# A change to a kernel

A Trainium2 kernel in raw Bass for eight cores. Each change is traced through the code before it is run; then its result is given, and at the end why.

## The inputs

From the reference program:

~~~python
D_MODEL = 2048
BATCH = 1
SEQ = 512
DEPTH = 1
CHUNK = 64
Q_BLOCK = 128
HEAD_DIM = 128
N_HEADS = D_MODEL // HEAD_DIM
A_HEADS = N_HEADS // 4
A_SUB = HEAD_DIM // 2
B_HEADS = N_HEADS // 2
B_KV_HEADS = B_HEADS // 4
WINDOW = 128
W_CHUNKS = WINDOW // CHUNK
C_HEADS = N_HEADS - A_HEADS - B_HEADS
IDX_HEADS = 8
IDX_DIM = 64
TOPK_MAX = 256
NUM_BUCKETS = 32
MAX_DISTANCE = 128
D_FF = 5632
CONV_W = 3
EPS = 1e-6
A_Q = A_HEADS * 2 * A_SUB
A_V = A_HEADS * HEAD_DIM
B_Q = B_HEADS * HEAD_DIM
B_KV = B_KV_HEADS * HEAD_DIM
C_Q = C_HEADS * HEAD_DIM
C_KV = HEAD_DIM
C_IQ = IDX_HEADS * IDX_DIM
IN_SIZES = (A_Q, A_Q, A_V, B_Q, B_KV, B_KV, C_Q, C_KV, C_KV, C_IQ, IDX_DIM, IDX_HEADS)
SPLIT_POINTS = tuple(int(s) for s in np.cumsum(IN_SIZES)[:-1])
D_IN = int(sum(IN_SIZES))
kernel_name = 'hybrid_parallel_heads_chunk_causal_encoder'
_drawn_inputs = setup_inputs
def setup_inputs(seed: int = 0) -> dict:
    key = jax.random.key(seed)
    ks = jax.random.split(key, 24)
    def nrm(k, shape, s):
        return jax.random.normal(k, shape, jnp.float32) * s
    def gain(k, shape):
        return 1.0 + 0.05 * jax.random.normal(k, shape, jnp.float32)
    return {
        'x': nrm(ks[0], (BATCH, SEQ, D_MODEL), 1.0),
        'rel_bias': nrm(ks[1], (NUM_BUCKETS, N_HEADS), 0.3),
        'norm1_g': gain(ks[2], (DEPTH, D_MODEL)),
        'w_in': nrm(ks[3], (DEPTH, D_MODEL, D_IN), D_MODEL ** -0.5),
        'a_q_norm': gain(ks[4], (DEPTH, A_SUB)),
        'a_k_norm': gain(ks[5], (DEPTH, A_SUB)),
        'a_lambda_q1': nrm(ks[6], (DEPTH, A_SUB), 0.1),
        'a_lambda_k1': nrm(ks[7], (DEPTH, A_SUB), 0.1),
        'a_lambda_q2': nrm(ks[8], (DEPTH, A_SUB), 0.1),
        'a_lambda_k2': nrm(ks[9], (DEPTH, A_SUB), 0.1),
        'a_subln': gain(ks[10], (DEPTH, HEAD_DIM)),
        'b_q_norm': gain(ks[11], (DEPTH, HEAD_DIM)),
        'b_k_norm': gain(ks[12], (DEPTH, HEAD_DIM)),
        'b_sinks': nrm(ks[13], (DEPTH, B_HEADS), 0.5),
        'c_q_norm': gain(ks[14], (DEPTH, HEAD_DIM)),
        'c_k_norm': gain(ks[15], (DEPTH, HEAD_DIM)),
        'w_out': nrm(ks[16], (DEPTH, D_MODEL, D_MODEL), D_MODEL ** -0.5),
        'norm2_g': gain(ks[17], (DEPTH, D_MODEL)),
        'w_up': nrm(ks[18], (DEPTH, D_MODEL, 2 * D_FF), D_MODEL ** -0.5),
        'conv_w': nrm(ks[19], (DEPTH, CONV_W, D_FF), CONV_W ** -0.5),
        'conv_b': nrm(ks[20], (DEPTH, D_FF), 0.02),
        'w_down': nrm(ks[21], (DEPTH, D_FF, D_MODEL), D_FF ** -0.5),
    }
def setup_inputs(seed=0):
    import zlib
    import numpy as np
    out = dict(_drawn_inputs(seed))
    spreads = {}
    factors = {'a_q_norm': 2.92,
     'a_lambda_q1': 157.688,
     'a_lambda_k2': 135.146,
     'b_q_norm': 8.0,
     'b_k_norm': 8.0,
     'b_sinks': 8.0,
     'c_q_norm': 8.0,
     'c_k_norm': 8.0,
     'conv_b': 5.46,
     'a_subln': 3.111,
     'a_lambda_k1': 5.055}
    for name, (base, spread) in spreads.items():
        noise = np.random.default_rng([zlib.crc32(name.encode()), seed]).standard_normal(out[name].shape)
        drawn = base * np.exp(spread * noise) if base else spread * noise
        out[name] = __import__('jax').numpy.asarray(drawn.astype(out[name].dtype))
    for name, factor in factors.items():
        out[name] = (out[name] * factor).astype(out[name].dtype)
    return out
~~~

## The kernel

This version passes the check below. Parts that the changes do not touch are left out, as marked.

~~~python
import math
import numpy as np
import concourse.bass as bass
from concourse import mybir
F32 = mybir.dt.float32
F32R = mybir.dt.float32r
ALU = mybir.AluOpType
ACT = mybir.ActivationFunctionType
AX = mybir.AxisListType
CORES = 8
P = 128
SEQ, D = 512, 2048
CHUNK = 64
HD = 128
A_SUB = HD // 2
IDX_HEADS, IDX_DIM = 8, 64
TOPK = 128
BUCKETS = 32
D_FF = 5632
EPS = 1e-6
LAM_INIT = 0.8 - 0.6 * math.exp(0.0)
HIDDEN = -1e30
TAKEN = -(2.0 ** 127)
CONV_W = 3
OWN = SEQ // CORES
ROWS = OWN + CONV_W - 1
TT = SEQ // P
KT = D // P
BLK = 512
COLS = D // BLK
HEADS = D // HD
SUPER = D_FF // BLK
FT = D_FF // P
BIAS_SPAN = 640
B_KEYS = 256
B_SLOT = SEQ - B_KEYS
MAX_DISTANCE = 128
FAR = (SEQ - ROWS + 1 - MAX_DISTANCE) // 4 * 4
B_NEAR = SEQ - 3 * CHUNK
W_IN_BLOCKS = [
    ("ckv", [(3584, 128), (4352, 72), (3712, 128)], (0, 1, 2, 3)),
    ("iq", [(3840, 512)], None),
    ("ak", [(512, 512)], (0, 1, 2, 3)),
    ("aq", [(0, 512)], None),
    ("cq", [(3072, 512)], None),
    ("bkv", [(2560, 512)], (2, 3)),
    ("bq0", [(1536, 512)], None),
    ("bq1", [(2048, 512)], None),
    ("xv", [], None),
    ("av", [(1024, 512)], None),
]
BLOCK = {name: b for b, (name, _, _) in enumerate(W_IN_BLOCKS)}
NORMS = {"ckv": (1, 128), "ak": (8, 64), "bkv": (2, 128), "aq": (8, 64), "cq": (4, 128), "bq0": (4, 128), "bq1": (4, 128)}
G1, G2, PA_Q, PA_K, PB_Q, PB_K, PC_Q, PC_K, PA_SUB, N_PARAMS = 0, 16, 32, 33, 34, 35, 36, 37, 38, 39
GAIN = {"ckv": PC_K, "ak": PA_K, "bkv": PB_K, "aq": PA_Q, "cq": PC_Q, "bq0": PB_Q, "bq1": PB_Q}
Q_HEADS = {"aq": 0, "cq": 12, "bq0": 4, "bq1": 8}
K_PIECES = {"ckv": 1, "ak": 4, "bkv": 2}
HEAD_ORDER = [0, 1, 2, 3, 12, 13, 14, 15, 4, 5, 6, 7, 8, 9, 10, 11]
GROUPS = [HEAD_ORDER[4 * g:4 * g + 4] for g in range(4)]
OUT_GROUPS = [1, 0, 2, 3]
OUT_TILES = [(GROUPS[g][0] + 2 * j, c) for g in OUT_GROUPS[:2] for c in range(COLS) for j in range(2)]
OUT_COLS_AT = len(OUT_TILES)
OUT_TILES += [(GROUPS[g][0] + 2 * j, c) for c in range(COLS) for g in OUT_GROUPS[2:] for j in range(2)]
OUT_COL_TILES = (len(OUT_TILES) - OUT_COLS_AT) // COLS
PAIRS = KT // 2
IN_TILES = PAIRS * len(W_IN_BLOCKS)
CKV_FIRST = 2
IN_ORDER = [(BLOCK["ckv"], j) for j in range(CKV_FIRST)]
for j in range(PAIRS):
    IN_ORDER += [(BLOCK["iq"], j)] + [(BLOCK["ckv"], j + CKV_FIRST)] * (j + CKV_FIRST < PAIRS)
for name in ("aq", "ak", "bkv", "cq", "bq0", "bq1"):
    IN_ORDER += [(BLOCK[name], j) for j in range(PAIRS)]
for j in range(PAIRS):
    IN_ORDER += [(BLOCK["xv"], j), (BLOCK["av"], j)]
TILE_NO = {(W_IN_BLOCKS[b][0], j): i for i, (b, j) in enumerate(IN_ORDER)}
LAST_OF = {b: TILE_NO[name, PAIRS - 1] for name, b in BLOCK.items()}
EVAC_ORDER = sorted(LAST_OF, key=LAST_OF.get)
Q_BANK = {"iq": 7, "aq": 0}
ROW_BLOCKS = {"cq": (0, 7), "bq0": (1, 2), "bq1": (7, 3)}
WIDE_BLOCKS = [BLOCK[name] for name in ROW_BLOCKS]
NARROW = [BLOCK[name] for name in ("iq", "ak", "aq", "bkv")]
XV_BANKS, MIXED_X_RING, AV_BANK = (0, 1), 3, 3
OUT_BANKS, OUT_HALO = (0, 1, 7, 3), 2
UP_BANKS, GATE_BANKS = (7, 2), (0, 1)
XV_AT = TILE_NO["xv", 0]
OUT_AT = IN_TILES
UP_AT = OUT_AT + len(OUT_TILES)
DOWN_AT = UP_AT + 2 * PAIRS * SUPER
DOWN_PAIRS = FT // 2
TILES = DOWN_AT + COLS * DOWN_PAIRS
OUT_PARTS = [(c, slice(c * BLK, (c + 1) * BLK)) for c in range(COLS - 1)]
OUT_PARTS += [(COLS - 1, slice(n, n + BLK // 2)) for n in (D - BLK, D - BLK // 2)]
HI_RING = 5
AHEAD = HI_RING - 1
SOFT_RING, PT_RING, OT_RING = 4, 2, 3
SQ_RING = 8
COL_GROUPS = 4
B_HALF_END = TILE_NO["bkv", PAIRS // 2 - 1] + 1
KEYS_END = LAST_OF[BLOCK["bkv"]] + 1
WIDE_FROM = KEYS_END
HALO = ROWS - OWN
INDEX_END, XQ_BEGIN, A_KEYS_END, C_END, C_SOFT_END, NAT_END, SOFT_END = 32, 37, 50, 62, 65, 54, 73
SPARE_END, MIX_END, A_END = 62, 90, 90
def group_of(f):
    return "a" if f < 4 else "b" if f < 12 else "c"
def width(i):
    return sum(n for _, n in W_IN_BLOCKS[IN_ORDER[i][0]][1]) if i < IN_TILES else BLK
def parts_of(i):
    return 4 if i < IN_TILES and W_IN_BLOCKS[IN_ORDER[i][0]][2] else 2
def program_steps():
    beside = [[] for _ in range(4 * (TILES + 8))]
    def put(at, *new):
        beside[int(4 * at + 1e-6)] += new
    put(4.25, ("bias_copy",))
    for part, at in enumerate((1.25, 3, 6.75, 10)):
        put(at, ("sumsq", part))
    put(11, ("ss",))
    put(12.75, ("rstd1q",))
    put(15.75, ("lam",))
    for name, norm, root, scale, turn, apart in (("ckv", 17, 18.5, 20, 23.5, 0.25), ("ak", 32, 33.75, 36, 38.25, 0.5), ("bkv", 40, 41.5, 44.5, 51.5, 1)):
        b = BLOCK[name]
        for n, t in enumerate(W_IN_BLOCKS[b][2]):
            put(norm + apart * n, ("knorm", b, t))
            put(scale + apart * n, ("kscale", b, t))
        put(root, ("kroot", b))
        for j in range(K_PIECES[name]):
            put(turn + apart * j, ("kturn", b, j))
    put(18, ("iw",))
    for name, norm, scale, turn in (("aq", 27.25, 28.25, 29.25), ("cq", 51.25, 53.25, 55), ("bq0", 58.5, 61, 63), ("bq1", 65.5, 66.75, 67.5)):
        b = BLOCK[name]
        if name in ROW_BLOCKS:
            put(LAST_OF[b] + (1 if name == "bq1" else 1.75), ("evac", b))
        put(norm, ("qnorm", b))
        put(scale, ("qscale", b))
        put(turn, ("qturn", b))
    put(20, ("iqturn",))
    put(22.25, ("ikturn",))
    for h in range(IDX_HEADS):
        put(24.25 + 0.25 * h, ("index", h))
    for r in range(TOPK // 8):
        put(26.5 + 0.3 * r, ("topk", r))
    put(33, ("hide",))
    for n, load, parts in ((0, B_HALF_END, (38, 39)), (1, B_HALF_END, (40, 41)), (2, 44.5, (49, 50)), (3, 48.75, (54, 55)),
                           (4, 58, (63,)), (5, SPARE_END + 0.25, (65.5,))):
        put(load, ("bias_load", n))
        for part, at in enumerate(parts):
            put(at, ("bias_mask", n, part))
    slots = [42, 44, 46, 48, 49.75, 51, 52.25, 56, 57.5, 59, 60.5, 62, 63.25, 63.75, 65, 66, 66.75, 68, 68.75, 69.25, 70, 70.5,
             71.25, MIX_END - 1.75]
    in_slot = GROUPS[0] + [None] * 3 + GROUPS[1] + [None] * 2 + HEAD_ORDER[8:] + [None] * 3
    in_slot = [HEAD_ORDER.index(f) if f is not None else None for f in in_slot]
    for s, at in enumerate(slots):
        for kind, back in (("soft", 1), ("turn", 2), ("scores", 0)):
            if s >= back and in_slot[s - back] is not None:
                put(at, (kind, in_slot[s - back]))
        turned = in_slot[s - 3] if s >= 3 else None
        if turned is not None and turned > 4 and turned % 4 == 3:
            put(at, ("mix", turned // 4))
    put(38.5, ("xq",))
    put(KEYS_END + 0.5, ("pad",))
    for k in range(KT):
        at = XV_AT + k // 2 * 2 + 0.5 * (k % 2)
        put(at - 1, ("xhalf", k))
        put(at + 0.5, ("mixedx", k))
    put(XV_AT, ("probs",))
    put(OUT_AT + 0.5, ("alast",))
    put(OUT_AT + 0.5, ("aones",))
    put(OUT_AT + 1, ("asquare",))
    put(OUT_AT + 2, ("asum",))
    put(OUT_AT + 4, ("aspread",))
    put(OUT_AT + 5, ("ascale",))
    put(MIX_END, ("resid",))
    for c in range(COLS):
        at = OUT_AT + OUT_COLS_AT + OUT_COL_TILES * (c + 1)
        turn = at + 3.25 if c < COLS - 1 else at + 2
        put(at + 1.75, ("osquare", c))
        put(turn, ("xturn", c))
        put(turn + 0.25, ("xgain", c))
    put(UP_AT + 1, ("ohalo",))
    put(UP_AT + 4, ("root2",))
    put(UP_AT + 4, ("hturn",))
    put(UP_AT + 4.5, ("hsum",))
    put(UP_AT + 7, ("dup",))
    put(UP_AT + 7.5, ("root2h",))
    put(UP_AT + 8.5, ("flag",))
    for s in range(SUPER):
        at = UP_AT + 2 * PAIRS * (s + 1)
        put(at + 1.25, ("gturn", s))
        put(at + 2, ("conv", s))
        put(at + 3, ("uturn", s))
        put(at + 4, ("gelu", s))
        put(at + 4.5, ("gate", s))
    for n, (c, _) in enumerate(OUT_PARTS):
        at = DOWN_AT + DOWN_PAIRS * (c + 1)
        put(at + 1.5 if c < COLS - 1 else at - 0.25, ("dfold", n))
    def prepared(i):
        if i >= KEYS_END:
            return []
        if i < IN_TILES and IN_ORDER[i][0] == BLOCK["ckv"]:
            j = IN_ORDER[i][1]
            if j == 0:
                return [("xsplit", 0), ("split", 0), ("xsplit", 1)]
            return [("xsplit", 2 * j), ("xsplit", 2 * j + 1), ("split", i)]
        return [("split", i)]
    steps = [("bias_rows",)]
    for i in range(AHEAD):
        steps += prepared(i)
    for i in range(TILES):
        if i + AHEAD < TILES:
            steps += prepared(i + AHEAD)
        for q in range(4):
            if parts_of(i) == 4:
                steps.append(("mm", i, q))
            elif q % 2 == 0:
                steps.append(("mm", i, q // 2))
            if q == 3:
                if i < XV_AT and IN_ORDER[i][1] == PAIRS - 1 and W_IN_BLOCKS[IN_ORDER[i][0]][0] not in ROW_BLOCKS:
                    steps.append(("evac", IN_ORDER[i][0]))
                elif OUT_AT + OUT_COLS_AT <= i < UP_AT and (i - OUT_AT - OUT_COLS_AT) % OUT_COL_TILES == OUT_COL_TILES - 1:
                    steps.append(("oevac", (i - OUT_AT - OUT_COLS_AT) // OUT_COL_TILES))
                elif UP_AT <= i < DOWN_AT and (i - UP_AT) % (2 * PAIRS) == PAIRS - 1:
                    steps.append(("uevac", (i - UP_AT) // 16))
                elif UP_AT <= i < DOWN_AT and (i - UP_AT) % (2 * PAIRS) == 2 * PAIRS - 1:
                    steps.append(("gevac", (i - UP_AT) // 16))
                elif i >= DOWN_AT and (i - DOWN_AT) % DOWN_PAIRS == DOWN_PAIRS - 1:
                    steps.append(("devac", (i - DOWN_AT) // DOWN_PAIRS))
            steps += beside[4 * i + q]
    return steps
def shared_uses(steps):
    uses, former, at = {}, {}, 0
    banks = [4, 5, 6]
    one = {"ss", "rstd1q", "iw", "kturn", "ikturn", "qturn", "index", "turn", "asum", "aspread", "mix", "xturn", "hturn", "hsum", "dup", "gturn", "uturn", "dfold"}
    for s in steps:
        need = 1 if s[0] in one else 2 if s[0] in ("bias_rows", "iqturn") else 0
        if s[0] == "scores":
            need = 2 if group_of(HEAD_ORDER[s[1]]) == "a" else 1
        for part in range(need):
            b = banks[at % len(banks)]
            uses.setdefault(s, []).append((b, former.get(b), at + 1))
            former[b] = (s, part)
            at += 1
    return uses
def trunk_kernel(nc, xT, xq, w_ckv, w_in, w_q, x_and_v, w_out, w_up, w_down, par_in, conv_in, lam_in, sinks_in, far_in, rel_bias, one_hot,
                 mask_ac, row_flag, out):
    steps = program_steps()
    uses = shared_uses(steps)
    assert uses[("ss",)][0][1] is None
    nth, seen = {}, {}
    for s in steps:
        nth[s] = seen[s[0]] = seen.get(s[0], 0) + 1
    soft_no, count = [], 0
    for f in HEAD_ORDER:
        soft_no.append(count)
        count += 2 if group_of(f) == "a" else 1
    k_norms = [BLOCK[n] for n in ("ckv", "ak", "bkv")]
    q_norms = [BLOCK[n] for n in Q_HEADS]
    evacs_before, total = {}, 0
    for b in EVAC_ORDER:
        tiles = W_IN_BLOCKS[b][2]
        evacs_before[b] = total
        total += len(tiles) if tiles else 1
    full_before, total = [], 0
    for _, _, tiles in W_IN_BLOCKS:
        full_before.append(total)
        total += len(tiles) - 1 if tiles else 0
    normed_by, total = {}, 0
    for b in k_norms:
        total += len(W_IN_BLOCKS[b][2])
        normed_by[b] = total
    at = (nc.sbuf_base + 63) // 64 * 64
    def place(nbytes):
        nonlocal at
        start = at
        at += (nbytes + 31) // 32 * 32
        assert at <= nc.sbuf_usable_end, (at, nc.sbuf_usable_end)
        return start
    def tensor(name, shape, dt, offset):
        return nc.alloc_sbuf_tensor_at(name, [P, *shape], dt, offset=offset)
    TILE = 2 * BLK * 4
    acts_at = place(2 * KT * SEQ * 4)
    hi_at = place(HI_RING * TILE)
    KEYS_SIZE = 26624
    keys_at = place(KEYS_SIZE)
    EARLY_SIZE = (TT * BLK + 2 * SEQ) * 4
    early_at = place(EARLY_SIZE)
    rows_at = place((HEADS + PT_RING * 4) * ROWS * 4 + SEQ * 4)
    natq_at = place(BLK * 4)
    late_at = place(2 * OT_RING * 4 * ROWS * 4)
    pick = tensor("pick", [HALO], F32, place(32))
    ident = tensor("ident", [P], F32, place(P * 4))
    fold = tensor("fold", [P], F32, place(P * 4))
    reverse = tensor("reverse", [ROWS], F32, place(ROWS * 4))
    flip = tensor("flip", [ROWS], F32, place(ROWS * 4))
    ones = tensor("ones", [1], F32, place(32))
    share = tensor("share", [P // COL_GROUPS], F32, place(P // COL_GROUPS * 4))
    minus_half = tensor("minus_half", [32], F32, place(128))
    par = tensor("par", [N_PARAMS], F32, place(N_PARAMS * 4))
    kmask_at = place(SEQ * 4)
    kmask_ac = tensor("kmask_ac", [SEQ], F32, kmask_at)
    conv_par = tensor("conv_par", [FT, 4], F32, kmask_at)
    def column(name, n):
        return tensor(name, [n], F32, place(4 * n))
    ss_x, mean_sq, rstd1, rstd1q, iw = column("ss_x", 4), column("mean_sq", 32), column("rstd1", 4), column("rstd1q", 1), column("iw", 8)
    k_ss, k_rstd, q_ss, q_rstd = column("k_ss", 32), column("k_rstd", 32), column("q_ss", 8), column("q_rstd", 8)
    top8, neg_max, row_sum = column("top8", 8), column("neg_max", 8), column("row_sum", 8)
    sink_exp, inv_sum, sinks, neg_sinks = column("sink_exp", 8), column("inv_sum", 8), column("sinks", 8), column("neg_sinks", 8)
    ratio = column("ratio", 8)
    far_bias = column("far_bias", HEADS)
    lam_sum, lam_exp, neg_lam = column("lam_sum", 2), column("lam_exp", 2), column("neg_lam", 2)
    ss2, ss2_sum, rstd2, flag = column("ss2", 4), column("ss2_sum", 1), column("rstd2", 1), column("flag", 1)
    rstd2g, rstd2_dup, halo_ss = column("rstd2g", 1), column("rstd2_dup", 1), column("halo_ss", 1)
    ring = (nc.sbuf_usable_end - at) // TILE
    raw_at = place(ring * TILE)
    QUARTER, LO_AT = KT * P * 4, KT * SEQ * 4
    HALF_K = KT // 2
    acts_hi = tensor("acts_hi", [2, TT, HALF_K, P], F32R, acts_at)
    acts_lo = tensor("acts_lo", [2, TT, HALF_K, P], F32R, acts_at + LO_AT)
    x_raw = tensor("x_raw", [2, TT, HALF_K, P], F32, acts_at + LO_AT)
    def all_quarters(acts, k, n=1):
        half, first = divmod(k, HALF_K)
        return acts[:, half, :, first, :] if n == 1 else acts[:, half, :, first:first + n, :]
    def quarter(acts, t, k):
        return acts[:, k // HALF_K, t, k % HALF_K, :]
    def both_halves(first, then, half):
        return [acts_at + n * LO_AT + half * LO_AT // 2 + q * QUARTER // 2 for n in range(2) for q in range(first, then)]
    halves = both_halves(2, 3, 0)
    bias = [tensor(f"bias{n}", [2, SEQ], F32, a) for n, a in enumerate(halves)]
    bias_b = [tensor(f"bias_b{n}", [4, B_KEYS], F32, a) for n, a in enumerate((halves[0], raw_at))]
    soft = [tensor(f"soft{n}", [SOFT_RING // 2, SEQ], F32, a + QUARTER // 2) for n, a in enumerate(halves)]
    soft_b = tensor("soft_b", [SOFT_RING, B_KEYS], F32, halves[0] + QUARTER // 2)
    def slots(start, end):
        return [start + n * TILE for n in range((end - start) // TILE)]
    X2_AT = early_at + 4096 - KT * ROWS * 4
    assert X2_AT >= keys_at + 24576 and early_at == keys_at + KEYS_SIZE
    late_slot = slots(late_at, late_at + 2 * OT_RING * 4 * ROWS * 4)
    ring_slots = slots(raw_at, raw_at + ring * TILE)
    half_ends = [TILE_NO["ak", PAIRS // 2 * (half + 1) - 1] + 1 for half in range(2)]
    gated_from = {keys_at + n * TILE: UP_AT + 16 * 4 * n + 16 for n in range(3)}
    SPARE = ring_slots[0]
    wide_places = [(half_ends[half], a, TILES) for half in range(2) for a in both_halves(0, 1, half)]
    wide_places += [(KEYS_END, hi_at + n * TILE, TILES) for n in (1, 3)]
    wide_places += [(KEYS_END + 1, a, TILES) for a in both_halves(2, 3, 1)]
    wide_places += [(end, a, min(gated_from.get(b, TILES) for b in (a, a + TILE))) for end, a in ((A_KEYS_END, keys_at), (A_END, keys_at + 2 * TILE))]
    wide_places += [(C_SOFT_END, halves[1], TILES), (SOFT_END, halves[0], TILES)]
    single_places = [(INDEX_END, early_at + 2 * TILE, TILES), (NAT_END, early_at + TILE, TILES), (C_END, keys_at + 4 * TILE, TILES),
                     (MIX_END, keys_at + 5 * TILE, TILES), (SOFT_END, SPARE, TILES), (UP_AT, hi_at, TILES)]
    qT = tensor("qT", [HEADS, ROWS], F32, rows_at)
    pT_at = rows_at + HEADS * ROWS * 4
    MIX = 2 * 4 * ROWS * 4
    mixed = [tensor(f"mixed{n}", [2, 4, ROWS], F32, a) for n, a in enumerate((late_at + KT * ROWS * 4, pT_at))]
    assert 2 * OT_RING * 4 * ROWS * 4 >= KT * ROWS * 4 + MIX and PT_RING * 4 * ROWS * 4 >= MIX
    iq_stack = tensor("iq_stack", [IDX_HEADS, ROWS], F32R, pT_at)
    selection = tensor("selection", [SEQ], F32, pT_at + PT_RING * 4 * ROWS * 4)
    squares_first = tensor("squares_first", [BLK], F32, pT_at)
    squares_then = tensor("squares_then", [BLK], F32, pT_at + PT_RING * 4 * ROWS * 4)
    resid = tensor("resid", [D], F32, rows_at)
    kT_a = tensor("kT_a", [4, SEQ], F32, keys_at)
    MIXED_X_AT = keys_at + 8192 + TT * 4 * ROWS * 4
    assert MIXED_X_AT + MIXED_X_RING * 4 * ROWS * 4 <= keys_at + 16384
    mixed_a = tensor("mixed_a", [TT, 4, ROWS], F32, keys_at + 8192)
    probs_hi = tensor("probs_hi", [TT, 4, ROWS], F32R, late_at)
    probs_lo = tensor("probs_lo", [TT, 4, ROWS], F32R, keys_at + 8192)
    x_hi = tensor("x_hi", [2, TT, P], F32R, early_at)
    mixed_x = tensor("mixed_x", [MIXED_X_RING, 4 * ROWS], F32, MIXED_X_AT)
    a_squares = tensor("a_squares", [4 * ROWS], F32, MIXED_X_AT)
# ... lines 366 to 387 left out
    PAD = HALO * (COLS - 1)
# ... lines 389 to 399 left out
    def take(i, address, done, landing):
        slot_of.append(address)
        wait_of.append(done)
        landing_of.append(landing)
        used[address] = used.get(address, 0) + (landing == address)
        use_of.append(used[landing])
    for i in range(WIDE_FROM):
        address, done = free[i]
        take(i, address, done, address)
        if address not in late_slot or len(free) <= XQ_BEGIN:
            free.append((address, i + 1))
    left = {a: done for a, done in free[WIDE_FROM:] if a in ring_slots}
    wide_places += [(max(left[a], left[a + TILE]), a, TILES) for a in ring_slots[1::2]]
    single_places.append((left[SPARE], SPARE, SPARE_END))
    for i in range(WIDE_FROM, TILES, 2):
        double = min(p for p in wide_places if i + 2 <= p[2])
# ... lines 416 to 421 left out
        else:
            done, address, end = double
            apart = i + 2 == TILES
            for n in range(2):
                take(i + n, address + n * TILE, done, address + n * TILE * apart)
            wide_places.remove(double)
            wide_places.append((i + 2, address, end))
    w_raw = {a: tensor(f"w_raw{n}", [2, BLK], F32, a) for n, a in enumerate(used)}
    w_two = {a: tensor(f"w_two{n}", [4, BLK], F32, a) for n, a in enumerate(sorted({p[1] for p in wide_places}))}
    def tile_of(i):
        first = 2 * (slot_of[i] != landing_of[i])
        wide = i >= WIDE_FROM and landing_of[i] in landing_of[i - 1:i] + landing_of[i + 1:i + 2]
        return w_two[landing_of[i]][:, first:first + 2, :] if wide else w_raw[slot_of[i]][:]
    split_slots = list(dict.fromkeys(slot_of[:KEYS_END] + slot_of[XV_AT:OUT_AT:2]))
    w_lo = {a: tensor(f"w_lo{n}", [2, BLK], F32R, a) for n, a in enumerate(split_slots)}
    bank = [nc.alloc_psum_tensor(f"bank{b}", [P, BLK], F32) for b in range(8)]
    bias_dram = nc.dram_tensor("bias_dram", (HEADS, BIAS_SPAN), F32, kind="Internal").ap()
    def sem(name):
        return nc.alloc_semaphore(name)
# ... lines 441 to 454 left out
    hi_ready, lo_ready, pair_done, in_full, in_evac, shared_full = (sem("hi_ready"), sem("lo_ready"), sem("pair_done"), sem("in_full"),
                                                                   sem("in_evac"), sem("shared_full"))
# ... lines 457 to 476 left out
    def emptied(step, part):
# ... lines 478 to 482 left out
        if kind == "iqturn":
            return iq_ready, part + 1
        if kind == "turn" and step[1] < 4:
            return a_turned, step[1] + 1
        if kind == "turn":
            return pT_ready, step[1] - 3
        return {"ss": ss_taken, "rstd1q": rstd1q_ready, "iw": iw_ready, "kturn": k_turned, "ikturn": ik_ready, "qturn": q_turned, "index": relu_ready,
                "mix": oT_ready, "asum": a_summed, "aspread": a_ready, "xturn": x2_ready, "hturn": halo_x2_ready, "hsum": halo_summed, "dup": rstd2_dup_ready, "gturn": conv_ready,
                "uturn": act_ready, "dfold": out_ready}[kind], n
    def mixed_part(g, k):
        return mixed[k // 2 if g == 1 else g - 2][:, k % 2]
    def x_half(k, tile):
        return tile.rearrange("p a (b d) -> p (a b) d", b=2)[:, :, P * (k % 2):P * (k % 2 + 1)]
    def wide(ap):
        return ap.bitcast(F32)
    def heads4(b):
        return bank[b][:, 0:4 * ROWS].rearrange("p (j r) -> p j r", j=4)
    def over(ap, n, size):
        return ap.rearrange("p (n a) -> p n a", a=1).to_broadcast([ap.shape[0], n, size])
    def norm_source(step):
        b = step[1]
        g, w = NORMS[W_IN_BLOCKS[b][0]]
        if step[0] == "qnorm":
            return natq[0:ROWS, 0:g * w], (g, w), q_ss[0:ROWS, 0:g]
        return nat[:, step[2], 0:g * w], (g, w), k_ss[:, step[2] * g:(step[2] + 1) * g]
    def every_head(rows, heads, size):
        return rows.rearrange("p (a s) -> p a s", a=1).to_broadcast([ROWS, heads, size])
# ... lines 510 to 512 left out
    B_FIRST = soft_no[8]
    def soft_rows(a):
        return soft_b[:, a % SOFT_RING, :] if a >= B_FIRST else soft[a % SOFT_RING // 2][:, a % 2, :]
    LAST_FIRST = ("qnorm", BLOCK["cq"])
    def squares_of(step):
        return squares_first if norm_no[step] <= norm_no[LAST_FIRST] else squares_then
    norm_no = {s: n for n, s in enumerate(s for s in steps if s[0] in ("knorm", "qnorm"))}
    def tiles_evacuated(b, n=None):
        tiles = W_IN_BLOCKS[b][2]
        return evacs_before[b] + (n + 1 if n is not None else len(tiles) if tiles else 1)
# ... lines 523 to 525 left out
    def _(sp):
        def load_tile(i):
            b, j = IN_ORDER[i]
            if wait_of[i]:
                sp.wait_ge(pair_done, wait_of[i])
            sp.dma_start(w_raw[slot_of[i]][:, :, 0:width(i)], w_in[NARROW.index(b) * PAIRS + j] if b else w_ckv[j]).then_inc(raw_in[landing_of[i]], 16)
        def load_two(i):
            sp.wait_ge(pair_done, max(wait_of[i:i + 2]))
            if i < XV_AT:
                src = w_q[(i - WIDE_FROM) // 2]
            elif i < OUT_AT:
                src = x_and_v[(i - XV_AT) // 2]
            elif i < UP_AT:
                src = w_out[(i - OUT_AT) // 2]
# ... lines 540 to 556 left out
        for i in range(1, TILE_NO["iq", PAIRS - 1] + 1):
            b, j = IN_ORDER[i]
            if b == BLOCK["ckv"]:
                sp.dma_start(all_quarters(x_raw, 2 * j, 2), xT[j]).then_inc(x_in[j], 16)
            load_tile(i)
# ... lines 562 to 576 left out
    def _(pool):
# ... lines 578 to 580 left out
        def linked(ins):
            nonlocal chain
            ins.then_inc(pool_chain, 1)
            chain += 1
        def settle():
            pool.wait_ge(pool_chain, chain)
        def diagonal(out_ap, n, base, step):
            linked(nc.gpsimd.affine_select(out=out_ap, in_=out_ap, compare_op=ALU.not_equal, fill=1.0, base=base,
                                           pattern=[[step, n]], channel_multiplier=1))
# ... lines 590 to 602 left out
        def inverse_root(out_ap, sums, n, ready):
            rows, cols = sums.shape
            first = OWN if sums.shape[0] == HALO else 0
            scratch = mean_sq[first:first + rows, 0:cols]
            linked(nc.gpsimd.tensor_scalar(scratch, sums, 1.0 / n, EPS, ALU.mult, ALU.add))
            settle()
            nc.gpsimd.tensor_tensor(out_ap, scratch, minus_half[first:first + rows, 0:cols], ALU.pow).then_inc(ready, 1)
            ready_at[ready] = ready_at.get(ready, 0) + 1
            pool.wait_ge(ready, ready_at[ready])
        ready_at = {}
        pool.wait_ge(consts, 1)
        for step in steps:
# ... lines 615 to 639 left out
            elif kind == "bias_load":
# ... lines 641 to 644 left out
                else:
                    pool.wait_ge(pair_done, SPARE_END if step[1] == 5 else B_HALF_END)
                src = bass.AP(tensor=bias_dram.tensor, offset=f0 * BIAS_SPAN + near, ap=[[1, ROWS], [BIAS_SPAN, heads], [1, SEQ - near]])
                pool.dma_start(dst[:, :, near - s0:], src).then_inc(bias_loaded[step[1]], 16)
# ... lines 649 to 670 left out
            elif kind == "resid":
                pool.wait_ge(pair_done, MIX_END)
                pool.dma_start(resid[0:OWN, :], xq[0:OWN, :]).then_inc(resid_loaded, 16)
                pool.wait_ge(q_turned, len(q_norms))
# ... lines 675 to 687 left out
    def _(act):
        def copy(dst, src, ready=None, scale=1.0):
            ins = nc.scalar.activation(dst, src, ACT.Copy, scale=scale)
            if ready is not None:
                ins.then_inc(ready, 1)
        for step in steps:
# ... lines 694 to 715 left out
            elif kind == "lam":
                act.wait_ge(lam_summed, 1)
                nc.scalar.activation(lam_exp[:], lam_sum[:], ACT.Exp).then_inc(lam_exped, 1)
            elif kind == "evac":
                b = step[1]
                name, _, tiles = W_IN_BLOCKS[b]
                last = LAST_OF[b] + 1
                if name in ROW_BLOCKS:
                    act.wait_ge(q_turned, q_norms.index(b))
# ... lines 725 to 739 left out
                for m, t in enumerate(tiles):
                    if m < len(tiles) - 1:
                        act.wait_ge(in_full, full_before[b] + m + 1)
                    else:
                        act.wait_ge(pair_done, last)
                    scale, acc = rstd1[:, t:t + 1], bank[t]
                    if name == "ckv":
                        copy(nat[:, t, 0:192], acc[:, 0:192], None, scale)
                        copy(nat[:, t, 192:256], acc[:, 128:192], None, scale)
                        if t == TT - 1:
                            copy(nat[:, t, 256:264], acc[:, 192:200], None, scale)
                        copy(v_c[:, t, :], acc[:, 200:328], in_evac, scale)
                    elif name == "ak":
                        copy(nat[:, t, :], acc[:], in_evac, scale)
                    else:
                        copy(nat[:, t, 0:256], acc[:, 0:256], None, scale)
                        copy(v_b[:, t - 2, :], acc[:, 256:512], in_evac, scale)
            elif kind in ("knorm", "qnorm"):
                src, (g, w), _ = norm_source(step)
# ... lines 759 to 767 left out
                nc.scalar.activation(squares_of(step)[0:src.shape[0], 0:g * w], src, ACT.Square,
                                     scale=rstd1q[0:ROWS, :] if kind == "qnorm" else 1.0).then_inc(squares_ready, 1)
            elif kind == "kturn":
                _, b, j = step
                name = W_IN_BLOCKS[b][0]
                act.wait_ge(shared_full, shared_value)
                act.wait_ge(par_ready, 1)
                if name == "bkv":
                    copy(kT_b[:, j, :], bank[shared][:, 0:B_KEYS], k_turned, par[:, PB_K:PB_K + 1])
                else:
                    copy(kT_c[:] if name == "ckv" else kT_a[:, j, :], bank[shared][:], k_turned, par[:, GAIN[name]:GAIN[name] + 1])
            elif kind == "qturn":
                name = W_IN_BLOCKS[step[1]][0]
# ... lines 781 to 791 left out
            elif kind == "index":
                h = step[1]
                act.wait_ge(shared_full, shared_value)
                if h >= 2:
                    act.wait_ge(scored, h - 1)
                nc.scalar.activation(relu[0:ROWS, h % 2, :], bank[shared][0:ROWS, :], ACT.Relu, scale=IDX_DIM ** -0.5).then_inc(relu_ready, 1)
            elif kind == "soft":
                f = HEAD_ORDER[step[1]]
                m = B_KEYS if group_of(f) == "b" else SEQ
                a0 = soft_no[step[1]]
                for a in range(a0, a0 + (2 if group_of(f) == "a" else 1)):
                    act.wait_ge(logits_ready, a + 1)
                    s, c = soft_rows(a)[0:ROWS, 0:m], slice(a % 8, a % 8 + 1)
                    ins = nc.scalar.activation(s, s, ACT.Exp, bias=neg_max[0:ROWS, c], scale=-1.0, accum_out=row_sum[0:ROWS, c])
                    if group_of(f) == "b":
                        ins = nc.scalar.activation(sink_exp[0:ROWS, c], sinks[0:ROWS, f - 4:f - 3], ACT.Exp, bias=neg_max[0:ROWS, c])
                    ins.then_inc(exp_ready, 1)
            elif kind == "turn" and step[1] >= 4:
                m = step[1]
                g = m // 4
# ... lines 812 to 817 left out
                for k in range(0, kts, 2):
                    copy(mixed[k // 2 if g == 1 else g - 2][:, :, m % 4, :], heads4(shared)[:, k:k + 2, :], pT_ready if k == kts - 2 else None)
            elif kind == "probs":
                act.wait_ge(a_turned, 4)
                act.wait_ge(pair_done, XV_AT)
                for t in range(0, TT, 2):
                    copy(probs_hi[:, t:t + 2], mixed_a[:, t:t + 2], probs_hi_ready)
            elif kind == "xhalf":
                k = step[1]
                i = XV_AT + k // 2 * 2
                act.wait_ge(raw_in[landing_of[i]], 16 * use_of[i])
                if k >= 2:
                    act.wait_ge(mixed_x_full, k - 1)
                copy(x_hi[:, k % 2], x_half(k, tile_of(i)), x_half_hi)
            elif kind == "mixedx":
                k = step[1]
                act.wait_ge(mixed_x_full, k + 1)
                if k >= MIXED_X_RING:
                    act.wait_ge(pair_done, XV_AT + k - MIXED_X_RING + 1)
                copy(mixed_x[:, k % MIXED_X_RING, :], bank[XV_BANKS[k % 2]][:, 0:4 * ROWS], mixed_x_ready, par[:, G1 + k:G1 + k + 1])
            elif kind == "asquare":
# ... lines 839 to 869 left out
            elif kind == "conv":
# ... lines 871 to 875 left out
                for j in range(4):
                    cp = conv_par[:, 4 * s + j, :]
                    ins = nc.scalar.activation(conv[:, j, :], heads4(g_bank)[:, j, 0:OWN], ACT.Identity, scale=cp[:, 2:3], bias=cp[:, 3:4])
                ins.then_inc(conv_begun, 1)
            elif kind == "gelu":
# ... lines 881 to 900 left out
    def _(dve):
        chain = 0
        def linked(ins):
            nonlocal chain
            ins.then_inc(dve_chain, 1)
            chain += 1
        def settle():
            dve.wait_ge(dve_chain, chain)
        v = nc.vector
        for step in steps:
# ... lines 911 to 927 left out
            elif kind == "xq":
                dve.wait_ge(pair_done, XQ_BEGIN + 1)
                own = slice(P - ROWS, P)
                v.tensor_tensor(xq_own.rearrange("p (h k) r -> p h k r", h=2), wide(acts_hi[:, :, TT - 1, :, own]), wide(acts_lo[:, :, TT - 1, :, own]), ALU.add).then_inc(xq_ready, 1)
            elif kind == "evac" and W_IN_BLOCKS[step[1]][0] in ROW_BLOCKS:
                name = W_IN_BLOCKS[step[1]][0]
                own, halo = (bank[b] for b in ROW_BLOCKS[name])
                edge = natq[OWN:ROWS, :]
                dve.wait_ge(q_turned, q_norms.index(step[1]))
                dve.wait_ge(pair_done, LAST_OF[step[1]] + 1)
                linked(v.tensor_copy(edge, halo[0:HALO, :]))
                dve.wait_ge(own_copied, list(ROW_BLOCKS).index(name) + 1)
# ... lines 940 to 952 left out
            elif kind == "lam":
                for col, scale in ((PA_Q, -A_SUB ** -0.5), (PB_Q, -HD ** -0.5), (PC_Q, -HD ** -0.5)):
                    v.tensor_scalar(par[:, col:col + 1], par[:, col:col + 1], scale, None, ALU.mult)
                v.tensor_scalar(par[:, PA_SUB:PA_SUB + 1], par[:, PA_SUB:PA_SUB + 1], 1.0 - LAM_INIT, None, ALU.mult).then_inc(par_ready, 1)
                dve.wait_ge(lam_loaded, 32)
# ... lines 958 to 1023 left out
            elif kind == "scores":
# ... lines 1025 to 1033 left out
                for sub, (b, _, full) in enumerate(uses[step]):
# ... lines 1035 to 1037 left out
                    if before is not None:
                        dve.wait_ge(shared_full, uses[("turn", before)][0][2])
                    dve.wait_ge(shared_full, full)
                    v.tensor_tensor_reduce(s, bank[b][0:ROWS, 0:keys], biases, 1.0, first, ALU.add, ALU.min, neg_max[0:ROWS, c]).then_inc(logits_ready, 1)
            elif kind == "soft":
# ... lines 1043 to 1055 left out
                else:
# ... lines 1057 to 1063 left out
                    v.tensor_scalar(s0, s0, inv_sum[0:ROWS, c:c + 1], None, ALU.mult).then_inc(probs_ready, 1)
            elif kind == "probs":
                for t in range(0, TT, 2):
                    dve.wait_ge(probs_hi_ready, t // 2 + 1)
                    v.tensor_tensor(probs_lo[:, t:t + 2], mixed_a[:, t:t + 2], wide(probs_hi[:, t:t + 2]), ALU.subtract).then_inc(probs_split, 1)
            elif kind == "xhalf":
                k = step[1]
                i = XV_AT + k // 2 * 2
                dve.wait_ge(x_half_hi, k + 1)
                v.tensor_tensor(x_half(k, w_lo[slot_of[i]][:]), x_half(k, tile_of(i)), wide(x_hi[:, k % 2]), ALU.subtract).then_inc(x_half_split, 1)
            elif kind == "turn" and step[1] < 4:
                dve.wait_ge(shared_full, shared_value)
                v.tensor_tensor(mixed_a[:, :, step[1], :], heads4(shared), over(rstd1[:], TT, ROWS), ALU.mult).then_inc(a_turned, 1)
# ... lines 1077 to 1168 left out
    def _(pe):
        acc_emptied = {}
        def fresh(b):
            if b in acc_emptied:
                pe.wait_ge(*acc_emptied[b])
        def three(o, l_hi, l_lo, r_hi, r_lo, start, stop):
            nc.tensor.matmul(o, l_hi, r_hi, start=start, stop=False)
            nc.tensor.matmul(o, l_hi, r_lo, start=False, stop=False)
            return nc.tensor.matmul(o, l_lo, r_hi, start=False, stop=stop)
        def loaded(i, part):
            if part and i == TILES - 1:
                pe.wait_ge(last_half_in, 16)
            elif part == 0:
                pe.wait_ge(raw_in[landing_of[i]], 16 * use_of[i])
        def two_halves(i, b, lhs, first, last):
            for k in range(2):
                loaded(i, k)
                ins = nc.tensor.matmul(bank[b][OWN * k:OWN * (k + 1), :], lhs(k), tile_of(i)[:, k, :], start=first, stop=last)
            ins.then_inc(pair_done, 1)
        def own_rows(i, b, first, last, own_of):
            loaded(i, 0)
            for k in range(2):
                ins = nc.tensor.matmul(bank[b][OWN * k:OWN * (k + 1), :], own_of(k), tile_of(i)[:, k, :], start=first, stop=last)
            return ins
        def halo_rows(i, b, first, last, halo_of):
            for n in range(2):
                for k in range(2):
                    stationary = halo_of(n, k)
                    at = P // COL_GROUPS * (2 * n + k)
                    ins = nc.tensor.matmul(bank[b][at:at + stationary.shape[-1], :], stationary, tile_of(i - 1 + n)[:, k, :], start=first, stop=last)
                ins.then_inc(pair_done, 1)
        def rows_pair(i, part, product, b, first, last, emptied_by):
            k = part
            if part == 0:
                pe.wait_ge(lo_ready, i + 1)
                if first:
                    fresh(b)
                    acc_emptied[b] = emptied_by
            ins = product(k, w_hi[:, i % HI_RING, k, :], w_lo[slot_of[i]][:, k, :], first and k == 0, last and k == 1)
            if part == 1:
                ins.then_inc(pair_done, 1)
        def mixed_values(j):
            pe.wait_ge(mixed_x_ready, 2 * j + 2)
            if j == 0:
                fresh(AV_BANK)
                acc_emptied[AV_BANK] = (a_copied, 1)
            values = tile_of(XV_AT + 2 * j + 1)
            for k in range(2):
                for h in range(4):
                    cols = slice(ROWS * h, ROWS * (h + 1))
                    ins = nc.tensor.matmul(bank[AV_BANK][:, cols], values[:, k, HD * h:HD * (h + 1)],
                                           mixed_x[:, (2 * j + k) % MIXED_X_RING, cols], start=j == k == h == 0, stop=j == PAIRS - 1 and k == 1 and h == 3)
                ins.then_inc(pair_done, 1)
        def mm(i, part):
            if XV_AT <= i < OUT_AT:
                j, values = divmod(i - XV_AT, 2)
                if values:
                    if j and part == 0:
# ... lines 1227 to 1255 left out
                    def product(k, hi, lo, start, stop):
                        return three(bank[Q_BANK[name]][0:ROWS, :], quarter(acts_hi, TT - 1, 2 * j + k)[:, P - ROWS:],
                                     quarter(acts_lo, TT - 1, 2 * j + k)[:, P - ROWS:], hi, lo, start, stop)
# ... lines 1259 to 1276 left out
            elif i < UP_AT:
# ... lines 1278 to 1282 left out
                pe.wait_ge(*((oT_ready, g) if g else (a_ready, 1)))
                turn, turns = 2 * at + m % 4 // 2, HEADS // 2
                if turn == 0:
                    fresh(OUT_BANKS[c])
                    acc_emptied[OUT_BANKS[c]] = (resid_ready, c + 1)
                own_rows(i, OUT_BANKS[c], turn == 0, turn == turns - 1, lambda k: oT[:, at % OT_RING, m % 4 + k, :])
                if turn % 2:
                    if i == OUT_AT + 1:
                        fresh(OUT_HALO)
# ... lines 1292 to 1328 left out
        def transpose_rows(b, src, n, rows=ROWS):
            for j in range(n):
                ins = nc.tensor.transpose(bank[b][:, j * rows:(j + 1) * rows], src[0:rows, j * P:(j + 1) * P], ident[0:rows, 0:rows])
            return ins
        with_consts = False
        for step in steps:
# ... lines 1335 to 1405 left out
            elif kind == "scores":
                f = HEAD_ORDER[step[1]]
                grp = group_of(f)
                if step[1] % 4 == 0:
                    name = {0: "aq", 1: "cq", 2: "bq0", 3: "bq1"}[step[1] // 4]
                    pe.wait_ge(q_turned, nth[("qturn", BLOCK[name])])
                    keys_of = {"a": "ak", "b": "bkv", "c": "ckv"}[grp]
                    pe.wait_ge(k_turned, nth[("kturn", BLOCK[keys_of], K_PIECES[keys_of] - 1)])
                for sub, (b, former, _) in enumerate(uses[step]):
# ... lines 1415 to 1418 left out
                    nc.tensor.matmul(bank[b][0:ROWS, 0:keys.shape[-1]], qT[r, f, :], keys, start=True, stop=True).then_inc(shared_full, 1)
            elif kind == "turn":
                kts = 2 if group_of(HEAD_ORDER[step[1]]) == "b" else TT
                pe.wait_ge(probs_ready, n)
# ... lines 1423 to 1471 left out
def masks(core):
    slot = np.arange(SEQ)[None, :]
    row = np.arange(ROWS)[:, None]
    first = OWN * (core + 1) - SEQ
    chunk_of_key, chunk_of_row = (slot + first) // CHUNK, (SEQ - 1 - row + first) // CHUNK
    seen = (slot + first >= 0) & (chunk_of_key <= chunk_of_row)
    hide = np.float32(HIDDEN)
    mask_ac = np.where(seen, np.float32(0), hide).astype(np.float32)
    flag = np.where(np.arange(ROWS) < (OWN if core == 0 else ROWS), 1.0, 0.0).astype(np.float32)[:, None]
    return mask_ac, flag
def bucket_one_hot():
    rel = np.arange(BIAS_SPAN) - (SEQ - 1)
    half, exact = BUCKETS // 2, BUCKETS // 4
    n = np.abs(rel)
    ratio = np.log(np.maximum(n, 1).astype(np.float32) / np.float32(exact)) / np.float32(math.log(MAX_DISTANCE / exact))
    large = np.minimum(exact + (ratio * np.float32(half - exact)).astype(np.int32), half - 1)
    bucket = (rel > 0) * half + np.where(n < exact, n, large)
    return (bucket[None, :] == np.arange(BUCKETS)[:, None]).astype(np.float32)
def kernel(**inputs):
# ... lines 1491 to 1494 left out
    def tiles(w):
        return w.reshape(-1, 2, P, w.shape[-1]).transpose(0, 2, 1, 3)
    def block_cols(b):
        return np.concatenate([a["w_in"][:, c:c + n] for c, n in W_IN_BLOCKS[b][1]], axis=1)
# ... lines 1499 to 1501 left out
    def two_by_two(w):
        return w.reshape(-1, 2, P, 2, BLK).transpose(0, 2, 1, 3, 4).reshape(-1, P, 4, BLK)
    def gain(name):
        v = a[name]
        return (np.concatenate([v, v]) if len(v) < P else v).reshape(-1, P).T
# ... lines 1507 to 1522 left out
    for core in range(CORES):
# ... lines 1524 to 1537 left out
    args = [nc.dram_tensor(f"in_{n}", in_maps[0][n].shape, F32, kind="ExternalInput").ap() for n in names]
    args.append(nc.dram_tensor("out", (OWN, D), F32, kind="ExternalOutput").ap())
# ... lines 1540 to 1543 left out
~~~

## The check

Each version is built for the chip and then run in the instruction-level simulator with its race detector on. The run must end, and the outputs must be finite and agree with the reference within bounds. A version can fail by a data race, a semaphore race, a deadlock, NaN or inf, wrong values, a read of memory that it has not written, or a refusal by the build. The simulator fills memory that was never written with NaN and refuses most reads of bytes that still belong to an earlier tile.

## Change 1, to the kernel above

~~~diff
--- before.py
+++ after.py
@@ -99,8 +99,8 @@
 KEYS_END = LAST_OF[BLOCK["bkv"]] + 1
 WIDE_FROM = KEYS_END
 HALO = ROWS - OWN
-INDEX_END, XQ_BEGIN, A_KEYS_END, C_END, C_SOFT_END, NAT_END, SOFT_END = 32, 37, 50, 62, 65, 54, 73
-SPARE_END, MIX_END, A_END = 62, 90, 90
+INDEX_END, XQ_BEGIN, A_KEYS_END, C_END, C_SOFT_END, NAT_END, SOFT_END = 32, 37, 50, 62, 64, 54, 70
+SPARE_END, MIX_END, A_END = 62, 90, 86
 def group_of(f):
     return "a" if f < 4 else "b" if f < 12 else "c"
 def width(i):
@@ -117,7 +117,7 @@
     put(11, ("ss",))
     put(12.75, ("rstd1q",))
     put(15.75, ("lam",))
-    for name, norm, root, scale, turn, apart in (("ckv", 17, 18.5, 20, 23.5, 0.25), ("ak", 32, 33.75, 36, 38.25, 0.5), ("bkv", 40, 41.5, 44.5, 51.5, 1)):
+    for name, norm, root, scale, turn, apart in (("ckv", 17, 18.5, 20, 23.75, 0.25), ("ak", 32, 33.75, 36, 38.25, 0.5), ("bkv", 40, 41.5, 44.5, 51.5, 1)):
         b = BLOCK[name]
         for n, t in enumerate(W_IN_BLOCKS[b][2]):
             put(norm + apart * n, ("knorm", b, t))
@@ -126,10 +126,10 @@
         for j in range(K_PIECES[name]):
             put(turn + apart * j, ("kturn", b, j))
     put(18, ("iw",))
-    for name, norm, scale, turn in (("aq", 27.25, 28.25, 29.25), ("cq", 51.25, 53.25, 55), ("bq0", 58.5, 61, 63), ("bq1", 65.5, 66.75, 67.5)):
+    for name, norm, scale, turn in (("aq", 27.25, 28.25, 29.25), ("cq", 52.25, 53.75, 55.25), ("bq0", 58.5, 61, 63), ("bq1", 65.5, 66.75, 67.5)):
         b = BLOCK[name]
         if name in ROW_BLOCKS:
-            put(LAST_OF[b] + (1 if name == "bq1" else 1.75), ("evac", b))
+            put(LAST_OF[b] + {"cq": 3.25, "bq0": 1.75, "bq1": 1}[name], ("evac", b))
         put(norm, ("qnorm", b))
         put(scale, ("qscale", b))
         put(turn, ("qturn", b))
@@ -145,8 +145,8 @@
         put(load, ("bias_load", n))
         for part, at in enumerate(parts):
             put(at, ("bias_mask", n, part))
-    slots = [42, 44, 46, 48, 49.75, 51, 52.25, 56, 57.5, 59, 60.5, 62, 63.25, 63.75, 65, 66, 66.75, 68, 68.75, 69.25, 70, 70.5,
-             71.25, MIX_END - 1.75]
+    slots = [42, 44, 46, 48, 49.75, 51, 52.25, 56, 57.25, 58.5, 59.75, 61.25, 62.75, 63.75, 65, 65.75, 66.5, 67.5, 68, 68.5, 69, 69.75,
+             70.5, MIX_END - 1.75]
     in_slot = GROUPS[0] + [None] * 3 + GROUPS[1] + [None] * 2 + HEAD_ORDER[8:] + [None] * 3
     in_slot = [HEAD_ORDER.index(f) if f is not None else None for f in in_slot]
     for s, at in enumerate(slots):
@@ -160,9 +160,9 @@
     put(KEYS_END + 0.5, ("pad",))
     for k in range(KT):
         at = XV_AT + k // 2 * 2 + 0.5 * (k % 2)
-        put(at - 1, ("xhalf", k))
+        put(at - 1.25, ("xhalf", k))
         put(at + 0.5, ("mixedx", k))
-    put(XV_AT, ("probs",))
+    put(XV_AT - 0.9, ("probs",))
     put(OUT_AT + 0.5, ("alast",))
     put(OUT_AT + 0.5, ("aones",))
     put(OUT_AT + 1, ("asquare",))
~~~

### Trace

1. The hunks, in order.
 - Constants: `C_SOFT_END` 65→64 (frees `halves[1]`: `bias1`, `soft1`), `SOFT_END` 73→70 (frees `halves[0]`: `bias_b0`, `soft_b`; and `SPARE`: `bias_b1`), `A_END` 90→86 (frees `keys_at + 2 * TILE`: `probs_lo`, `mixed_x`, `a_squares`).
 - ckv `kturn` 23.5→23.75.
 - cq `qnorm`/`qscale`/`qturn` to 52.25/53.75/55.25; cq `evac` 48.75→50.25 (banks 0 and 7, `natq`).
 - Attention slots 8 to 22, most of them earlier.
 - `xhalf` a quarter tile earlier; `probs` 64→63.1.

2. Tile numbers: ckv and iq 0-15, aq 16-23, ak 24-31, bkv 32-39, cq 40-47, bq0 48-55, bq1 56-63, xv/av 64-79, so `XV_AT` = 64, `OUT_AT` = 80, `OUT_COLS_AT` = 16, `UP_AT` = 112. The slot list has 24 entries and `in_slot` has 4+3+4+2+8+3 = 24, so indices hold.

3. Is `halves[1]` free at `pair_done` 64? TILE is 4096 B and `w_two` 8192 B, covering `bias1` and `soft1`. Group c rows are 8..11; rows 10 and 11 lie in `soft1`. Order index 7 has scores at slot 10 (59.75), soft at 61.25 and turn at 62.75. That turn sits in `beside[251]`, after tile 62 and before any part of tile 63. The value 64 comes only from tile 63 (`halo_rows` increments twice, over `i - 1` and `i`). The Trainium skill states that matmuls start and complete in program order, so 64 implies that the transposes have read `soft1`. The DVE read of `bias1` precedes through `logits_ready`, `exp_ready`, `probs_ready`. Closed.

4. Is 70 enough for `halves[0]` and `SPARE`, when the last turn stands at 70.5? Order index 15 has scores at slot 20 (69), soft at 69.75, turn at 70.5, in `beside[282]`, tile 70. In the xv/av stretch the printed increments are those of `mixed_values(j)`, two per j. The guard `if j and part == 0:` skips j = 0, so it fits a lag of one pair (its next line is left out). Tile 67 then gives 66, tile 69 gives 68, tile 71 gives 69 and 70. ACT's `XV_AT + k - MIXED_X_RING + 1` agrees: k = 3 waits for 65, the first read of k = 0. So 70 is raised in `mm(71, 0)`, after the turn at 70.5. The old turn at 71.25 came after `mm(71, 0)` and could not have used 70; the moved slot makes the new number hold.

5. `A_END`. From `keys_at + 8192`, `probs_lo` takes 4·4·66·4 = 4224 B; `mixed_x` takes 3168 B from 12416, ending at 15584; `a_squares` lies over its first slot. The freed double tile covers 8192..16384. Tile 85 raises 86, since odd turns add two.
 - `probs_lo` is read by PE products through tile 78.
 - `mixed_x` is last read for j = 7, whose increments end at 80.
 - `a_squares` is consumed by `asum` on PE at 82, and `aspread` on PE is at 84. Both precede tile 85 on PE.

6. Could `ascale` at 85 still read that region? Value 90 also implied the PE wait on `a_ready` before tile 88; 86 does not. Only a tensor read by `ascale` from this range would be exposed. The printed tensors there are all finished before `aspread`. Other placements (366 to 387) and `ascale` are left out, so this remains a risk without a shown fault.

7. Does `probs` at 63.1 deadlock? int(252.4) = 252, after `mm(63, 0)`. ACT waits for `pair_done` 64, due when PE finishes tile 63. Between them PE has only bq0 `qturn` at 63. Its `put` comes earlier than that of `probs`, so ACT handles it first. Its DVE scale is at 61, and its shared bank was emptied by an earlier step. PE therefore reaches 64, ACT issues `probs_hi`, DVE follows with `probs_lo`, and tile 64 can run. `a_turned` 4 comes from slot 5 at 51.

8. `xhalf`. k = 0 is at 62.75, k = 1 at 63.25, k = 2 at 64.75, k = 14 at 76.75. For k = 2 ACT needs `mixed_x_full` ≥ 1, from `mm(64, 0)` at 64.0, with DVE's halves 0 and 1 already issued. For k = 3, at 65.25, it needs 2, from the second part at 64.5. `x_hi[:, k % 2]` keeps its guard. Even if tile 64's load waited for 64, PE would reach that without `xhalf`; DVE's soft for index 7 is at 61.25. `x_hi` covers the first 4096 B of `early_at`, while the single tile place there begins at `early_at + TILE`, so they are disjoint.

9. The cq chain. `evac` at 50.25 needs `q_turned` 1 (aq at 29.25). Bank 7 next starts accumulating for bq1 at tile 56, bank 0 at tile 64. `qturn` at 55.25 precedes slot 7 at 56. bq0 `evac` at 56.75 needs `q_turned` 2, after 55.25. `squares_first` lies over `mixed[1]`, first written by ACT in c turns from slot 9 (58.5), which depend on the cq queries being finished. Closed.

10. ckv `kturn` at 23.75 is now behind the aq `evac` inserted at tile 23, q = 3. That evac depends on `pair_done` 24 from `mm(23, 1)`, already ahead on PE, and aq's accumulator is bank 0, not a shared bank. Index heads still begin at 24.25, and `nat` is not rewritten until the ak evac after tile 31.

11. Slots against their producers. Slot 17 is at 67.5, the same index as bq1 `qturn`. The `qturn` is put first, so PE and ACT issue it before scores of index 12. Load 4 at 58 follows slot 8 (57.25); its mask at 63 precedes slot 13 (63.75). The load 5 masks at 65.5 precede slot 17. `shared_uses` recomputes banks 4, 5, 6, and each use in the attention slots (scores, turn, mix) is emptied by its own step. For kT_c, slot 10 at 59.75 still precedes `C_END` = 62.

12. Weighing. The riskiest visible access is the load into `halves[0]` at 70; the turn at 70.5 precedes the `mixed_values` increments of tile 71. The 64 is likewise the first safe value. The residual risk is an unseen `ascale` operand in the region freed at 86, which would be a data race. No printed line shows one, so a pass is forecast.

Verdict before the run: it passes the check (chance of passing: 77 in 100).

### Result

The version passed the check. It also gave the right result on a Trainium2 chip.

## Why change 1 passed

A near version failed with a data race:

~~~text
RaceCondition: Single-core race (core 0)
WRITE(w_two5_198) without proper synchronization with prior op READ(bias1_92) which is DVE instruction #202, but this WRITE is only synchronized with DVE instructions through #201. The current op is SDMA packets on HWDGE queue of SP (qSPDynamicHW) engines 0,1,2,3,4,5,6,7,8,9,10,11,12,13,14,15 (#87 on engine 0).
[cut]
~~~

From that version to this one:

~~~diff
--- before.py
+++ after.py
@@ -146,5 +146,5 @@
         for part, at in enumerate(parts):
             put(at, ("bias_mask", n, part))
-    slots = [42, 44, 46, 48, 49.75, 51, 52.25, 56, 57.5, 59, 60.5, 62, 63.25, 63.75, 65, 65.75, 66.5, 67.5, 68, 68.5, 69, 69.75,
+    slots = [42, 44, 46, 48, 49.75, 51, 52.25, 56, 57.25, 58.5, 59.75, 61.25, 62.75, 63.75, 65, 65.75, 66.5, 67.5, 68, 68.5, 69, 69.75,
              70.5, MIX_END - 1.75]
     in_slot = GROUPS[0] + [None] * 3 + GROUPS[1] + [None] * 2 + HEAD_ORDER[8:] + [None] * 3
~~~

The tightest place is the tile loaded over `halves[1]`, which holds `bias1` and `soft1`. With `C_SOFT_END` at 64, SP issues it once `pair_done` reaches 64. PE order keeps it right: `("turn", 7)` waits on `probs_ready` before PE raises that count. Here index 7 has scores at 59.75, soft at 61.25 and turn at 62.75, before `mm(63, 0)`. Reaching 64 therefore implies that DVE's scores read of `bias1` and PE's read of `soft1` are done.

In the near version, also with 64, the three stood at 60.5, 62 and 63.25, so the turn followed `mm(63, 0)`. Its message says the write to `w_two5_198` was ordered only through DVE #201, while #202 reads `bias1_92`. Likely #201 is the end of soft for index 6, which PE's turn for index 6 waited on, and #202 the scores reduction of index 7. So both increments of tile 63 come in its first part, before the turn at 63.25; that call of `halo_rows` is not printed. The rule, that a `pair_done` value covers only waits PE has passed before raising it, comes from the code, and the message confirms it. The kernel before the change had 65 as the bound.

The trace in hindsight. The forecast was right. Step 3 decided it: `beside[251]` stands before any part of tile 63. Step 7, "due when PE finishes tile 63", with the bq0 `qturn` in between, is false: the near run shows 64 raised in the first part of tile 63, before that `qturn`. Step 12, "The 64 is likewise the first safe value", is false: 63 is also raised only in tile 63, after the turn at 62.75; tile 61 gives 62.

Step 4's lag rested on a left-out line, supported by the `mixedx` wait. Step 6 left open the unseen `ascale` operands; the pass shows no race there in the simulator, and the one chip run gave the right result.

To carry over. When a count that frees a buffer is lowered together with a schedule, place the last dependent PE wait against the exact part of the tile that raises that count. A quarter-tile position after the first part can already be too late.
